# Conditioning phase: the first norm's statistics, modulation and high-half copies are interleaved with the adaptive-weight stream

A Trainium2 kernel in raw Bass, reviewed for correctness before it was run.

## The reference

~~~python
import jax, jax.numpy as jnp
from jax import lax
import numpy as np
D_MODEL = 1024
BATCH = 1
SEQ = 1024
DEPTH = 1
DEC_BATCH = 8
DEC_SEQ = 8
PAST_LEN = 8192
PAGE_SIZE = 128
CONV_DIM = D_MODEL // 2
CONV_W = 3
GLA_HEADS = 4
GLA_DK = D_MODEL // 2
GLA_DV = D_MODEL
GLA_HEAD_K = GLA_DK // GLA_HEADS
GLA_HEAD_V = GLA_DV // GLA_HEADS
GLA_GATE_RANK = 16
GLA_GATE_TAU = 16.0
GLA_CHUNK = 16
PEER_HEADS = 8
PEER_NKEYS = 128
PEER_EXPERTS = PEER_NKEYS * PEER_NKEYS
PEER_QDIM = 256
PEER_HALF = PEER_QDIM // 2
PEER_TOPK = 16
PEER_BLOCK = 128
N_MOD = 6
EPS = 1e-6
IN_SIZES = (CONV_DIM, CONV_DIM, CONV_DIM, GLA_DK, GLA_DK, GLA_DV, GLA_DV, D_MODEL, D_MODEL, GLA_GATE_RANK)
W_IN_COLS = sum(IN_SIZES)
kernel_name = "hybrid_conv_gla_peer_decoder_step"
def rms_norm(x, w):
    x32 = x.astype(jnp.float32)
    y = x32 * lax.rsqrt(jnp.mean(x32 * x32, axis=-1, keepdims=True) + EPS)
    return (y * w.astype(jnp.float32)).astype(x.dtype)
def short_conv(u, buf, w, bias):
    t = u.shape[1]
    full = jnp.concatenate([buf.astype(u.dtype), u], axis=1)
    y = bias + w[CONV_W - 1] * full[:, CONV_W - 1:CONV_W - 1 + t]
    for i in range(CONV_W - 1):
        y = y + w[i] * full[:, i:i + t]
    return y, full[:, t:].astype(buf.dtype)
def gla_chunked(q, k, v, log_a, s0):
    b, t, h, _ = q.shape
    dv = v.shape[-1]
    n_chunks = -(-t // GLA_CHUNK)
    pad = n_chunks * GLA_CHUNK - t
    def prep(a):
        a = jnp.pad(a.astype(jnp.float32), ((0, 0), (0, pad), (0, 0), (0, 0)))
        return a.reshape(b, n_chunks, GLA_CHUNK, h, a.shape[-1]).transpose(1, 0, 3, 2, 4)
    qc, kc, vc, gc = prep(q), prep(k), prep(v), prep(log_a)
    causal = jnp.tril(jnp.ones((GLA_CHUNK, GLA_CHUNK), dtype=bool))[None, None, :, :, None]
    def step(s, inp):
        qi, ki, vi, gi = inp
        cum = jnp.cumsum(gi, axis=2)
        o_inter = jnp.einsum('bhcd,bhde->bhce', qi * jnp.exp(cum), s)
        rel = cum[:, :, :, None, :] - cum[:, :, None, :, :]
        decay = jnp.exp(jnp.where(causal, rel, -jnp.inf))
        scores = jnp.einsum('bhid,bhjd,bhijd->bhij', qi, ki, decay)
        o = o_inter + jnp.einsum('bhij,bhje->bhie', scores, vi)
        last = cum[:, :, -1:, :]
        s_new = jnp.exp(last[:, :, 0, :])[..., None] * s + jnp.einsum('bhjd,bhje->bhde', ki * jnp.exp(last - cum), vi)
        return s_new, o
    s_fin, o = lax.scan(step, s0.astype(jnp.float32), (qc, kc, vc, gc))
    o = o.transpose(1, 0, 3, 2, 4).reshape(b, n_chunks * GLA_CHUNK, h, dv)[:, :t]
    return o, s_fin
def mixer(h, conv_buf, gla_state, w_in, conv_w, conv_b, w_alpha, b_alpha, gla_norm_w, w_proj_a, w_proj_b, w_out):
    bsz, t, _ = h.shape
    points = [int(p) for p in np.cumsum(IN_SIZES)[:-1]]
    bg, cg, hin, q, k, v, r, ga, gb, alow = jnp.split(h @ w_in, points, axis=-1)
    y_conv, new_buf = short_conv(cg * hin, conv_buf, conv_w, conv_b)
    branch_a = (bg * y_conv) @ w_proj_a
    log_a = jax.nn.log_sigmoid((alow @ w_alpha + b_alpha).astype(jnp.float32)) / GLA_GATE_TAU
    qh = q.reshape(bsz, t, GLA_HEADS, GLA_HEAD_K) * (GLA_HEAD_K ** -0.5)
    kh = k.reshape(bsz, t, GLA_HEADS, GLA_HEAD_K)
    vh = v.reshape(bsz, t, GLA_HEADS, GLA_HEAD_V)
    ah = log_a.reshape(bsz, t, GLA_HEADS, GLA_HEAD_K)
    o, s_new = gla_chunked(qh, kh, vh, ah, gla_state)
    o = rms_norm(o.astype(h.dtype), gla_norm_w.reshape(GLA_HEADS, GLA_HEAD_V))
    o = o.reshape(bsz, t, GLA_DV) * jax.nn.silu(r)
    branch_b = o @ w_proj_b
    merged = jax.nn.sigmoid(ga) * branch_a + jax.nn.sigmoid(gb) * branch_b
    return merged @ w_out, new_buf, s_new.astype(gla_state.dtype)
def peer(h, wq, subkeys, u_tab, v_tab):
    b, t, d = h.shape
    n = b * t
    nb = -(-n // PEER_BLOCK)
    tokens = jnp.pad(h.reshape(n, d), ((0, nb * PEER_BLOCK - n), (0, 0))).reshape(nb, PEER_BLOCK, d)
    def block(xb):
        q = (xb @ wq).reshape(PEER_BLOCK, PEER_HEADS, 2, PEER_HALF)
        s = jnp.einsum('thpd,hpkd->thpk', q, subkeys)
        sv, si = lax.top_k(s, PEER_TOPK)
        cand = (sv[:, :, 0, :, None] + sv[:, :, 1, None, :]).reshape(PEER_BLOCK, PEER_HEADS, PEER_TOPK * PEER_TOPK)
        cand_id = (si[:, :, 0, :, None] * PEER_NKEYS + si[:, :, 1, None, :]).reshape(PEER_BLOCK, PEER_HEADS, PEER_TOPK * PEER_TOPK)
        top_v, top_i = lax.top_k(cand, PEER_TOPK)
        expert = jnp.take_along_axis(cand_id, top_i, axis=-1)
        gate = jax.nn.softmax(top_v.astype(jnp.float32), axis=-1).astype(xb.dtype)
        act = jax.nn.gelu(jnp.einsum('thkd,td->thk', u_tab[expert], xb))
        return jnp.einsum('thk,thkd->td', gate * act, v_tab[expert])
    out = lax.map(block, tokens)
    return out.reshape(nb * PEER_BLOCK, d)[:n].reshape(b, t, d)
def decoder_layer(x, c, conv_buf, gla_state, params):
    (n_mix_pre, n_mix_post, n_ffn_pre, n_ffn_post, w_ada, b_ada, w_in, conv_w, conv_b,
     w_alpha, b_alpha, gla_norm_w, w_proj_a, w_proj_b, w_out, peer_wq, peer_subkeys, peer_u, peer_v) = params
    mod = (jax.nn.silu(c) @ w_ada + b_ada)[:, None, :]
    sh1, sc1, g1, sh2, sc2, g2 = jnp.split(mod, N_MOD, axis=-1)
    h = rms_norm(x, n_mix_pre) * (1.0 + sc1) + sh1
    m, new_buf, new_state = mixer(h, conv_buf, gla_state, w_in, conv_w, conv_b, w_alpha, b_alpha,
                                  gla_norm_w, w_proj_a, w_proj_b, w_out)
    x = x + g1 * rms_norm(m, n_mix_post)
    h = rms_norm(x, n_ffn_pre) * (1.0 + sc2) + sh2
    x = x + g2 * rms_norm(peer(h, peer_wq, peer_subkeys, peer_u, peer_v), n_ffn_post)
    return x, new_buf, new_state
def setup_inputs(seed: int = 0) -> dict:
    key = jax.random.key(seed)
    ks = jax.random.split(key, 26)
    def nrm(k, shape, scale):
        return jax.random.normal(k, shape, jnp.float32) * scale
    def gain(k, width):
        return 1.0 + nrm(k, (DEPTH, width), 0.05)
    return {
        'x_prompt': nrm(ks[0], (BATCH, SEQ, D_MODEL), 1.0),
        'x_sample': nrm(ks[1], (DEC_BATCH, DEC_SEQ, D_MODEL), 1.0),
        'c_prompt': nrm(ks[2], (BATCH, D_MODEL), 1.0),
        'c_sample': nrm(ks[3], (DEC_BATCH, D_MODEL), 1.0),
        'state_conv': nrm(ks[4], (DEPTH, DEC_BATCH, CONV_W - 1, CONV_DIM), 1.0),
        'state_gla': nrm(ks[5], (DEPTH, DEC_BATCH, GLA_HEADS, GLA_HEAD_K, GLA_HEAD_V), 1.0),
        'norm_mix_pre': gain(ks[6], D_MODEL),
        'norm_mix_post': gain(ks[7], D_MODEL),
        'norm_ffn_pre': gain(ks[8], D_MODEL),
        'norm_ffn_post': gain(ks[9], D_MODEL),
        'w_ada': nrm(ks[10], (DEPTH, D_MODEL, N_MOD * D_MODEL), 0.5 * D_MODEL ** -0.5),
        'b_ada': nrm(ks[11], (DEPTH, N_MOD * D_MODEL), 0.02),
        'w_in': nrm(ks[12], (DEPTH, D_MODEL, W_IN_COLS), D_MODEL ** -0.5),
        'conv_w': nrm(ks[13], (DEPTH, CONV_W, CONV_DIM), CONV_W ** -0.5),
        'conv_b': nrm(ks[14], (DEPTH, CONV_DIM), 0.02),
        'w_alpha': nrm(ks[15], (DEPTH, GLA_GATE_RANK, GLA_DK), GLA_GATE_RANK ** -0.5),
        'b_alpha': nrm(ks[16], (DEPTH, GLA_DK), 0.1),
        'gla_norm_w': gain(ks[17], GLA_DV),
        'w_proj_a': nrm(ks[18], (DEPTH, CONV_DIM, D_MODEL), CONV_DIM ** -0.5),
        'w_proj_b': nrm(ks[19], (DEPTH, GLA_DV, D_MODEL), GLA_DV ** -0.5),
        'w_out': nrm(ks[20], (DEPTH, D_MODEL, D_MODEL), D_MODEL ** -0.5),
        'peer_wq': nrm(ks[21], (DEPTH, D_MODEL, PEER_HEADS * PEER_QDIM), D_MODEL ** -0.5),
        'peer_subkeys': nrm(ks[22], (DEPTH, PEER_HEADS, 2, PEER_NKEYS, PEER_HALF), PEER_HALF ** -0.5),
        'peer_u': nrm(ks[23], (DEPTH, PEER_EXPERTS, D_MODEL), D_MODEL ** -0.5),
        'peer_v': nrm(ks[24], (DEPTH, PEER_EXPERTS, D_MODEL), PEER_HEADS ** -0.5),
    }
def reference(x_prompt, x_sample, c_prompt, c_sample, state_conv, state_gla,
              norm_mix_pre, norm_mix_post, norm_ffn_pre, norm_ffn_post, w_ada, b_ada,
              w_in, conv_w, conv_b, w_alpha, b_alpha, gla_norm_w, w_proj_a, w_proj_b, w_out,
              peer_wq, peer_subkeys, peer_u, peer_v):
    yp, ys = x_prompt, x_sample
    conv_p, gla_p, conv_s, gla_s = [], [], [], []
    n_prompt = x_prompt.shape[0]
    for l in range(DEPTH):
        params = (norm_mix_pre[l], norm_mix_post[l], norm_ffn_pre[l], norm_ffn_post[l], w_ada[l], b_ada[l],
                  w_in[l], conv_w[l], conv_b[l], w_alpha[l], b_alpha[l], gla_norm_w[l],
                  w_proj_a[l], w_proj_b[l], w_out[l], peer_wq[l], peer_subkeys[l], peer_u[l], peer_v[l])
        buf0 = jnp.zeros((n_prompt, CONV_W - 1, CONV_DIM), state_conv.dtype)
        s0 = jnp.zeros((n_prompt, GLA_HEADS, GLA_HEAD_K, GLA_HEAD_V), state_gla.dtype)
        yp, bp, sp = decoder_layer(yp, c_prompt, buf0, s0, params)
        ys, bs, ss = decoder_layer(ys, c_sample, state_conv[l], state_gla[l], params)
        conv_p.append(bp)
        gla_p.append(sp)
        conv_s.append(bs)
        gla_s.append(ss)
    return (yp, ys, jnp.stack(conv_p), jnp.stack(gla_p), jnp.stack(conv_s), jnp.stack(gla_s))
_drawn_inputs = setup_inputs
def setup_inputs(seed=0):
    import zlib
    import numpy as np
    out = dict(_drawn_inputs(seed))
    spreads = {}
    factors = {'norm_ffn_post': 3.907, 'conv_b': 2.772}
    for name, (base, spread) in spreads.items():
        noise = np.random.default_rng([zlib.crc32(name.encode()), seed]).standard_normal(out[name].shape)
        drawn = base * np.exp(spread * noise) if base else spread * noise
        out[name] = __import__('jax').numpy.asarray(drawn.astype(out[name].dtype))
    for name, factor in factors.items():
        out[name] = (out[name] * factor).astype(out[name].dtype)
    return out
~~~

## The kernel before

This version passed the check below.

Parts that the change does not touch are left out, as marked.

~~~python
import numpy as np
import concourse.bass as bass
from concourse import mybir
from concourse.alu_op_type import AluOpType as ALU
from contextlib import ExitStack
F32 = mybir.dt.float32
F32R = mybir.dt.float32r
BF16 = mybir.dt.bfloat16
U32 = mybir.dt.uint32
ACT = mybir.ActivationFunctionType
AX = mybir.AxisListType
P = 128
D = 1024
KD = D // P
SEQ = 1024
NSEQ, LSEQ = 8, 8
T = SEQ + NSEQ * LSEQ
NC = 1 + NSEQ
NT = -(-T // P)
TAIL = T - (NT - 1) * P
NST = NT - 1 + NSEQ
TB = [(0, 384), (384, 384), (768, 320)]
CC = D // 2 // P
CW = 3
H, DK, DV = 4, 128, 256
RANK = 16
TAU = 16.0
LV = 7
PH, NK, TOPK = 8, 128, 16
HK = PH * TOPK
GR = 32
EPS = 1e-6
LOWEST = -3.0e38
ORDER = (0, 1, NT - 1) + tuple(range(2, NT - 1))
EARLY = 2 * P
LATE = EARLY + NSEQ * LSEQ
NROW = 4
GATE1, GAIN2, SHIFT2, GATE2 = range(NROW)
class Steps:
    def __init__(self, eng, sem, base=0):
        self.eng, self.sem, self.base, self.n = eng, sem, base, 0
    def __call__(self, ins, passed=None):
        self.n += 1
        ins.then_inc(self.sem, 1)
        self.eng.wait_ge(self.sem, self.base + self.n)
        if passed is not None:
            self.eng.sem_inc(passed, 1)
def rows(t):
    return P if t < NT - 1 else TAIL
def col(t):
# ... lines 51 to 71 left out
class Scope:
# ... lines 73 to 82 left out
    def sb(self, name, shape, dt=F32):
        return self.tensors.enter_context(self.nc.sbuf_tensor(f"{self.name}_{name}", shape, dt))
    def ps(self, name, shape):
        return self.tensors.enter_context(self.nc.psum_tensor(f"{self.name}_{name}", shape, F32))
    def sem(self, name):
        self.sems.append(self.nc.alloc_semaphore(f"{self.name}_{name}"))
        return self.sems[-1]
    def block(self):
        return self.engines.enter_context(self.nc.Block())
def project3(nc, banks, w_hi, w_lo, rhs_hi, rhs_lo, nk):
    for bank, (t0, n) in zip(banks, TB):
        for k in range(nk):
            hi, lo = rhs_hi[:, k, t0:t0 + n], rhs_lo[:, k, t0:t0 + n]
            nc.tensor.matmul(bank[:, 0:n], w_hi[:, k, :], hi, start=(k == 0), stop=False)
            nc.tensor.matmul(bank[:, 0:n], w_hi[:, k, :], lo, start=False, stop=False)
            last = nc.tensor.matmul(bank[:, 0:n], w_lo[:, k, :], hi, start=False, stop=(k == nk - 1))
        yield last
def split(nc, pool, hi, lo, raw, high, low, count):
    nc.gpsimd.tensor_copy(hi, raw).then_inc(high, 1)
    pool.wait_ge(high, count)
    nc.gpsimd.tensor_tensor(lo, raw, hi.bitcast(F32), ALU.subtract).then_inc(low, 1)
def norm_squares(nc, act, s, src, sq, ready=None, chunks=range(KD)):
    for k in chunks:
        if ready is not None:
            act.wait_ge(ready, k + 1)
        if k >= 2:
            act.wait_ge(s["summed"], k - 1)
        nc.scalar.activation(sq[:, k % 2, :], src[:, k, :], ACT.Square).then_inc(s["squared"], 1)
def norm_sums(nc, pe, s, ones, sq, banks, chunks=range(KD)):
    for k in chunks:
        pe.wait_ge(s["squared"], k + 1)
        for bank, (t0, n) in zip(banks, TB):
            last = nc.tensor.matmul(bank[:, 0:n], ones[:, :], sq[:, k % 2, t0:t0 + n],
                                    start=(k == 0), stop=(k == KD - 1))
        last.then_inc(s["summed"], 1)
def norm_roots(nc, act, s, banks, root, eps, width=D, base=0):
    for bank, (t0, n) in zip(banks, TB):
        nc.scalar.activation(root[:, t0:t0 + n], bank[:, 0:n], ACT.Ln, bias=eps[:, 0:1],
                             scale=1.0 / width).then_inc(s["logged"], 1)
    act.wait_ge(s["logged"], base + len(TB))
    nc.scalar.activation(root[:, :], root[:, :], ACT.Exp, scale=-0.5).then_inc(s["rooted"], 1)
def norm_sems(sc, tag=""):
    return {n: sc.sem(tag + n) for n in ("squared", "summed", "logged", "rooted")}
def modulate(nc, step, out, src, rstd, tmp, gain, shift, done):
    for k in range(KD):
        if k >= 1:
            step.eng.wait_ge(done, k)
        step(nc.vector.tensor_tensor(tmp[:, :], src[:, k, :], rstd[:, :], ALU.mult))
        for a, b in ((0, EARLY), (LATE, T)):
            nc.vector.tensor_scalar(out[:, k, a:b], tmp[:, a:b], gain[:, k, 0:1], shift[:, k, 0:1],
                                    ALU.mult, ALU.add)
        tail = tmp[:, EARLY:LATE].rearrange("p (s t) -> p s t", s=NSEQ)
        otail = out[:, k, EARLY:LATE].rearrange("p (s t) -> p s t", s=NSEQ)
        step(nc.vector.tensor_tensor(tail, tail, per_sequence(gain[:, k, 1:NC]), ALU.mult))
        nc.vector.tensor_tensor(otail, tail, per_sequence(shift[:, k, 1:NC]), ALU.add).then_inc(done, 1)
def condition_phase(nc, A, G):
    with Scope(nc, "cond") as sc:
        WN = 512
        NL = 6 * D // WN
        NBUF = 3
        h_hi, h_lo = G["h_hi"], G["h_lo"]
        x = sc.sb("x", [P, KD, T])
        w = sc.sb("w", [P, NBUF, KD, WN])
        c = sc.sb("c", [P, KD, NC])
        sc_c = sc.sb("silu_c", [P, KD, NC])
        rows_mod = sc.sb("rows_mod", [NC, 2, WN])
        mod = sc.sb("mod", [P, 6 * KD, NC])
        bias = sc.sb("bias", [P, 6 * KD])
        gains = sc.sb("gains", [P, 4, KD])
        sq = sc.sb("sq", [P, 2, T])
        root = sc.sb("root", [P, T])
        tmp = sc.sb("tmp", [P, T])
        gain, shift, gated = (sc.sb(n, [P, 2, KD, NC]) for n in ("gain", "shift", "gate"))
        lines = sc.sb("lines", [NC, NROW, D])
        row_mm, row_out, kept = (sc.sem(n) for n in "row_mm row_out kept".split())
        small_in, w_in = sc.sem("small_in"), [sc.sem(f"w_in{b}") for b in range(NBUF)]
        sig, silu, w_used, r_out, t_mm, mod_out, own, ready, done, high, low = (sc.sem(n) for n in (
            "sig silu w_used r_out t_mm mod_out own ready done high low").split())
        ns = norm_sems(sc)
        PS = G["PS"]
        x_in = [sc.sem(f"x_in{k}") for k in range(KD)]
        block = sc.block()
        NF = WN // P
        @block.sync
        def _(sp):
            for dst, src in ((c, A["cond"]), (bias, A["ada_bias"]), (gains, A["gains"])):
                sp.dma_start(dst[:], src).then_inc(small_in, 16)
            for n in range(NL):
                if n >= NBUF:
                    sp.wait_ge(w_used, n - NBUF + 1)
                sp.dma_start(w[:, n % NBUF], A["w_ada"][n]).then_inc(w_in[n % NBUF], 16)
                if n < KD:
                    sp.dma_start(x[:, n, :], A["x"][n]).then_inc(x_in[n], 16)
            for q in range(NROW):
                sp.wait_ge(row_out, q + 1)
                sp.dma_start(A["rows"][q], lines[:, q, :]).then_inc(kept, 16)
            for k in range(KD):
                sp.wait_ge(done, k + 1)
                for part in PARTS:
                    sp.dma_start(A["h1"][part.index, :, k, 0:part.n], x[:, k, part.first:part.first + part.n]).then_inc(kept, 16)
            sp.wait_ge(kept, 16 * (NROW + KD * len(PARTS)))
        @block.gpsimd
        def _(pool):
            nc.gpsimd.memset(G["ones"][:, :], 1.0).then_inc(ready, 1)
            nc.gpsimd.memset(G["eps"][:, :], EPS).then_inc(ready, 1)
            nc.gpsimd.memset(G["one"][:, :], 1.0).then_inc(ready, 1)
            nc.gpsimd.memset(G["ident"][:, :], 0.0).then_inc(ready, 1)
            pool.wait_ge(ready, 4)
            nc.gpsimd.affine_select(out=G["ident"][:, :], in_=G["ident"][:, :], compare_op=ALU.not_equal,
                                    fill=1.0, base=0, pattern=[[-1, P]], channel_multiplier=1).then_inc(ready, 1)
            nc.gpsimd.iota(G["iota"][:, :], [[1, P]], base=0, channel_multiplier=0,
                           allow_small_or_imprecise_dtypes=True).then_inc(ready, 1)
            for k in range(KD):
                pool.wait_ge(high, k + 1)
                nc.gpsimd.tensor_tensor(h_lo[:, k, :], x[:, k, :], h_hi[:, k, :].bitcast(F32), ALU.subtract)
        @block.scalar
        def _(act):
            act.wait_ge(small_in, 48)
            nc.scalar.activation(sc_c[:], c[:], ACT.Sigmoid).then_inc(sig, 1)
            for n in range(NL):
                act.wait_ge(w_used, n + 1)
                if n >= 2:
                    act.wait_ge(t_mm, n - 1)
                nc.scalar.activation(rows_mod[:, n % 2, :], PS[0:NC, n % 2, 0:WN], ACT.Copy).then_inc(r_out, 1)
                if 2 <= n < KD + 2:
                    act.wait_ge(x_in[n - 2], 16)
                    norm_squares(nc, act, ns, x, sq, chunks=(n - 2,))
            act.wait_ge(ready, 6)
            act.wait_ge(ns["summed"], KD)
            norm_roots(nc, act, ns, [PS[:, b] for b in (4, 5, 6)], root, G["eps"])
            for q in range(NROW):
                act.wait_ge(row_mm, q + 1)
                first = 2 * (q % 2)
                nc.scalar.activation(lines[:, q, :], PS[0:NC, first:first + 2, :].rearrange("c b d -> c (b d)"),
                                     ACT.Copy).then_inc(row_out, 1)
            for k in range(KD):
                act.wait_ge(done, k + 1)
                nc.scalar.activation(h_hi[:, k, :], x[:, k, :], ACT.Copy).then_inc(high, 1)
        @block.tensor
        def _(pe):
            pe.wait_ge(ready, 6)
            pe.wait_ge(silu, 1)
            def transposes(n):
                pe.wait_ge(r_out, n + 1)
                if n >= 2:
                    pe.wait_ge(mod_out, n - 1)
                for f in range(NF):
                    last = nc.tensor.transpose(PS[:, 2 + n % 2, f * NC:(f + 1) * NC],
                                               rows_mod[:, n % 2, f * P:(f + 1) * P], G["ident"][0:NC, 0:NC])
                last.then_inc(t_mm, 1)
            for n in range(NL):
                pe.wait_ge(w_in[n % NBUF], 16 * (n // NBUF) + 16)
                if n >= 2:
                    pe.wait_ge(r_out, n - 1)
                for k in range(KD):
                    last = nc.tensor.matmul(PS[0:NC, n % 2, 0:WN], sc_c[:, k, :], w[:, n % NBUF, k, :],
                                            start=(k == 0), stop=(k == KD - 1))
                last.then_inc(w_used, 1)
                if n:
                    transposes(n - 1)
                if 3 <= n < KD + 3:
                    norm_sums(nc, pe, ns, G["ones"], sq, [PS[:, b] for b in (4, 5, 6)], chunks=(n - 3,))
            transposes(NL - 1)
            pe.wait_ge(own, 6)
            for q, src in enumerate((gated[:, 0], gain[:, 1], shift[:, 1], gated[:, 1])):
                first = 2 * (q % 2)
                if q >= 2:
                    pe.wait_ge(row_out, q - 1)
                for k in range(KD):
                    last = nc.tensor.transpose(PS[0:NC, first + k // 4, k % 4 * P:(k % 4 + 1) * P], src[:, k, :], G["ident"][:, :])
                last.then_inc(row_mm, 1)
        @block.vector
        def _(dve):
            step = Steps(dve, own)
            dve.wait_ge(sig, 1)
            nc.vector.tensor_tensor(sc_c[:], sc_c[:], c[:], ALU.mult).then_inc(silu, 1)
            dve.wait_ge(small_in, 48)
            for n in range(NL):
                dve.wait_ge(t_mm, n + 1)
                nc.vector.tensor_tensor(mod[:, n * NF:(n + 1) * NF, :],
                                        PS[:, 2 + n % 2, 0:NF * NC].rearrange("p (b c) -> p b c", c=NC),
                                        bias[:, n * NF:(n + 1) * NF][:, :, None].broadcast_to([P, NF, NC]),
                                        ALU.add).then_inc(mod_out, 1)
            dve.wait_ge(mod_out, NL)
            dve.wait_ge(t_mm, NL)
            for n, (at_shift, at_scale, at_gate) in enumerate(((0, 1, 2), (3, 4, 5))):
                seg = lambda q: mod[:, q * KD:(q + 1) * KD, :]
                g = lambda q: gains[:, q, :][:, :, None].broadcast_to([P, KD, NC])
                step(nc.vector.scalar_tensor_tensor(out=gain[:, n], in0=seg(at_scale), scalar=1.0, in1=g(2 * n),
                                                    op0=ALU.add, op1=ALU.mult))
                step(nc.vector.tensor_tensor(gated[:, n], seg(at_gate), g(2 * n + 1), ALU.mult))
                step(nc.vector.tensor_copy(shift[:, n], seg(at_shift)))
            dve.wait_ge(ns["rooted"], 1)
            modulate(nc, step, x, x, root, tmp, gain[:, 0], shift[:, 0], done)
def heads_phase(nc, A, G):
    with Scope(nc, "gla") as sc:
        NW = 6
        NSLOT = 4
        SLOT = (0, 1, 2, 3, 0, 1)
        h_hi, h_lo, PS = G["h_hi"], G["h_lo"], G["PS"]
        w = sc.sb("w", [P, 2, KD, P])
        w_hi, w_lo = sc.sb("w_hi", [P, NSLOT, KD, P], F32R), sc.sb("w_lo", [P, NSLOT, KD, P], F32R)
        lw_hi, lw_lo = sc.sb("lw_hi", [P, KD, RANK], F32R), sc.sb("lw_lo", [P, KD, RANK], F32R)
        low = sc.sb("low", [RANK + 1, NT * P])
        w_alpha = sc.sb("w_alpha", [RANK + 1, H * DK])
        gnorm = sc.sb("gnorm", [P, 2 * H])
        q, k = sc.sb("q", [P, T]), sc.sb("k", [P, T])
        v = sc.sb("v", [P, NT, DV])
        g_hi, g_lo = sc.sb("g_hi", [P, NT, DK], F32R), sc.sb("g_lo", [P, NT, DK], F32R)
        soft = sc.sb("soft", [P, NT, DK])
        w_low = soft[:, 0, :].rearrange("p (k r) -> p k r", k=KD)
        r = sc.sb("r", [P, 2, T])
        o = sc.sb("o", [P, 2, T])
        E = sc.sb("E", [P, 2, LV + 2, P])
        Qc = sc.sb("Qc", [P, 3, P])
        decayed = sc.sb("decayed", [P, 4])
        least = r[:].rearrange("p e t -> p (e t)")[:, 0:NT * DK].rearrange("p (t d) -> p t d", d=DK)
        sT = sc.sb("sT", [P, P])
        kT = sc.sb("kT", [P, P])
        seq_rows = sc.sb("seq_rows", [TAIL, NSEQ])
        S = sc.sb("S", [P, DV])
        Ss = sc.sb("Ss", [P, NSEQ, DV])
        odd = Ss[:].rearrange("p s e -> p (s e)").rearrange("p (n l i) -> p n l i", n=2, i=P)
        Q2 = (sc.sb("Q", [P, LV, P]), odd[:, 0, 0:LV])
        K2 = (sc.sb("K", [P, LV + 1, P]), odd[:, 1, 0:LV + 1])
        sums, pairs = sc.sb("sums", [P, LV + 2, P], F32R), sc.sb("pairs", [P, LV + 1, P])
        sums_s, pairs_s = sc.sb("sums_s", [TAIL, LV + 2, TAIL], F32R), sc.sb("pairs_s", [TAIL, LV + 1, TAIL])
        SUMS, PAIRS = (sums, sums_s), (pairs, pairs_s)
        prod = soft[:, 0:LV + 1, :]
        kTs = E[0:TAIL, 1, 0:NSEQ, :]
        sg = v[:].rearrange("p t e -> p (t e)")[:, 0:2 * T].rearrange("p (e t) -> p e t", e=2)
        flat = soft[:].rearrange("p t d -> p (t d)")[:, 0:T]
        names = ("small_in low_in low_ready low_mm q_mm k_mm q_out k_out z_mm z_min z_abs g_ready v_mm v_out r_mm r_out r_sig "
                 "e_mm e_exp qk s_mm s_red t_mm t_out o_mm o_out st_mm st_out kts st_in st_saved st_free "
                 "sq_ready sums own act_own scaled normed o_free ob_saved high low_part passed lw_high lw_low "
                 "logged rooted masked masks_set g_high").split()
        M = {n: sc.sem(n) for n in names}
# ... lines 320 to 325 left out
        def _(sp):
# ... lines 327 to 333 left out
            for dst, src in ((w_alpha, A["w_alpha"]), (gnorm, A["gla_norm"]),
                             (seq_rows, A["seq_rows"]), (E[:, 0], A["mask_sums"][:, 0]), (pairs, A["mask_pairs"][:, 0]),
                             (E[0:TAIL, 1, :, 0:TAIL], A["mask_sums"][0:TAIL, 1, :, 0:TAIL]),
                             (pairs_s, A["mask_pairs"][0:TAIL, 1, :, 0:TAIL])):
                sp.dma_start(dst[:], src).then_inc(M["small_in"], 16)
            for b in range(2, NW):
                sp.wait_ge(M["low_part"], b - 1)
# ... lines 341 to 344 left out
            def put(i):
# ... lines 346 to 351 left out
                for part in PARTS:
                    sp.dma_start(A["ob"][part.index, :, bass.ds(i, 1), :, 0:part.n], o[:, None, :, part.first:part.first + part.n]).then_inc(M["ob_saved"], 16)
            with sp.Fori(1, H) as i:
                for b in range(4):
# ... lines 356 to 383 left out
        def _(pe):
# ... lines 385 to 395 left out
            with pe.Fori(0, H) as i:
# ... lines 397 to 399 left out
                pe.wait_ge(M["low_part"], NW * i + 2)
                pe.wait_ge(M["rooted"], i + 1)
                for last in project3(nc, [bank(3), bank(4), bank(5)], w_hi[:, 1], w_lo[:, 1], h_hi, h_lo, KD):
                    last.then_inc(M["k_mm"], 1)
# ... lines 404 to 422 left out
                for b in range(2):
# ... lines 424 to 426 left out
                    for last in project3(nc, [bank(3 * b), bank(3 * b + 1), bank(3 * b + 2)], w_hi[:, b], w_lo[:, b],
                                         h_hi, h_lo, KD):
                        last.then_inc(M["r_mm"], 1)
                pe.wait_ge(M["r_out"], 6 * i + 6)
                pe.wait_ge(M["g_ready"], 4 * i + 4)
                def exponents(t, n, kind):
# ... lines 433 to 458 left out
                for t, n, kind in tiles:
                    Q, K = Q2[t % 2], K2[t % 2]
                    pe.wait_ge(M["qk"], 3 * (NT * i + t) + 3)
                    if t >= 1:
                        pe.wait_ge(M["t_out"], NT * i + t)
                    nc.tensor.transpose(PS[:, 5, 0:DK], K[:, LV, :], G["ident"][:, :]).then_inc(M["t_mm"], 1)
                    if t >= 1:
                        pe.wait_ge(M["masked"], NT * i + t)
# ... lines 467 to 503 left out
        def _(act):
            act.sem_inc(M["rooted"], 1)
            act.wait_ge(M["small_in"], 112)
            nc.scalar.activation(sums[:], E[:, 0], ACT.Copy).then_inc(M["masks_set"], 1)
            nc.scalar.activation(sums_s[:], E[0:TAIL, 1, :, 0:TAIL], ACT.Copy).then_inc(M["masks_set"], 1)
            act.wait_ge(M["masks_set"], 2)
            with act.Fori(0, H) as i:
# ... lines 511 to 524 left out
                for t, n, _ in tiles:
                    act.wait_ge(M["v_mm"], NT * i + t + 1 + NT)
                    nc.scalar.activation(v[0:n, t, :], PS[0:n, 3 + t % 3, 0:DV], ACT.Copy).then_inc(M["v_out"], 1)
                    if t == 3:
                        act.wait_ge(M["g_ready"], 4 * i + 2)
                        nc.scalar.activation(g_hi[:, 0:NT - 1, :], soft[:, 0:NT - 1, :], ACT.Copy).then_inc(M["g_high"], 1)
                        nc.scalar.activation(g_hi[0:TAIL, NT - 1, :], soft[0:TAIL, NT - 1, :],
                                             ACT.Copy).then_inc(M["g_high"], 1)
                for b in range(6):
                    act.wait_ge(M["r_mm"], 6 * i + b + 1 + 6)
                    t0, n = TB[b % 3]
                    nc.scalar.activation(r[:, b // 3, t0:t0 + n], PS[:, b, 0:n], ACT.Copy).then_inc(M["r_out"], 1)
                def exps(t, n, kind):
                    act.wait_ge(M["e_mm"], NT * i + t + 1)
# ... lines 539 to 541 left out
                    dst = E[:, t % 2].rearrange("p (b l) i -> p b l i", l=3)[:, :, :, 0:n]
                    nc.scalar.activation(dst, src, ACT.Exp).then_inc(M["e_exp"], 1)
                def output(t, n, kind):
                    act.wait_ge(M["o_mm"], NT * i + t + 1)
                    if t == 0:
                        act.wait_ge(M["o_free"], i + 1)
                    nc.scalar.activation(o[:, :, col(t):col(t) + n],
                                         PS[:, 6, 0:2 * P].rearrange("p (e i) -> p e i", e=2)[:, :, 0:n],
                                         ACT.Copy).then_inc(M["o_out"], 1)
                exps(*tiles[0])
                exps(*tiles[1])
                for t, n, kind in tiles:
                    if t >= 1:
                        output(*tiles[t - 1])
                        act.wait_ge(M["st_mm"], NST * i + t)
                    act.wait_ge(M["t_mm"], NT * i + t + 1)
                    nc.scalar.activation(kT[0:n, :], PS[0:n, 5, 0:DK], ACT.Copy).then_inc(M["t_out"], 1)
                    if t + 2 < NT:
                        exps(*tiles[t + 2])
# ... lines 561 to 570 left out
        def _(dve):
            dve.wait_ge(M["small_in"], 112)
            nc.vector.memset(low[:, :], 1.0).then_inc(M["own"], 1)
            dve.wait_ge(M["own"], 1)
            dve.wait_ge(M["low_mm"], 1)
            for b, (t0, n) in enumerate(TB):
                last = nc.vector.tensor_copy(low[0:RANK, t0:t0 + n], PS[0:RANK, b, 0:n])
            last.then_inc(M["low_ready"], 1)
            OWN = 4
            with dve.Fori(0, H) as i:
# ... lines 581 to 593 left out
                for gg, low_z, _, _ in parts:
                    nc.vector.scalar_tensor_tensor(out=gg, in0=gg, scalar=-1.0 / TAU, in1=low_z, op0=ALU.mult,
                                                   op1=ALU.add).then_inc(M["g_ready"], 1)
                dve.wait_ge(M["g_high"], 2 * i + 2)
                for gg, _, hi, lo in parts:
                    nc.vector.tensor_tensor(lo, gg, hi.bitcast(F32), ALU.subtract).then_inc(M["g_ready"], 1)
                dve.wait_ge(M["g_ready"], 4 * i + 4)
                def decay(t, n, kind):
# ... lines 602 to 607 left out
                    nc.vector.tensor_tensor(Q[:, :, 0:n], Et[:, 0:LV, 0:n],
                                            q[:, None, tok].broadcast_to([P, LV, n]), ALU.mult).then_inc(M["qk"], 1)
                    nc.vector.tensor_tensor(K[:, 0:LV, 0:n], Et[:, 0:LV, 0:n],
                                            k[:, None, tok].broadcast_to([P, LV, n]), ALU.mult).then_inc(M["qk"], 1)
                    nc.vector.tensor_tensor(Qc[:, t % 3, 0:n], Et[:, LV, 0:n], q[:, tok], ALU.mult)
                    nc.vector.tensor_tensor(K[:, LV, 0:n], Et[:, LV + 1, 0:n], k[:, tok], ALU.mult).then_inc(M["qk"], 1)
                def state(t, n, kind):
# ... lines 615 to 617 left out
                    else:
                        dve.wait_ge(M["st_out"], NST * i + t)
                        nc.vector.scalar_tensor_tensor(out=S[:, :], in0=S[:, :], scalar=decayed[:, t % 4:t % 4 + 1],
                                                       in1=PS[:, 7, 0:DV], op0=ALU.mult,
                                                       op1=ALU.add).then_inc(M["st_out"], 1)
                decay(*tiles[0])
                dve.wait_ge(M["st_free"], i + 1)
                decay(*tiles[1])
                for t, n, kind in tiles:
# ... lines 627 to 635 left out
                    nc.vector.tensor_reduce(sT[0:n, 0:n], prod[0:n, :, 0:n].rearrange("p l i -> p i l"), AX.X,
                                            ALU.add).then_inc(M["s_red"], 1)
                    if t >= 1:
                        state(*tiles[t - 1])
# ... lines 640 to 646 left out
                for s in range(NSEQ):
                    dve.wait_ge(M["st_mm"], NST * i + NT + s)
                    nc.vector.scalar_tensor_tensor(out=Ss[:, s, :], in0=Ss[:, s, :],
                                                   scalar=Et[:, LV, (s + 1) * LSEQ - 1:(s + 1) * LSEQ],
                                                   in1=PS[:, 7 if s % 2 else 4, 0:DV], op0=ALU.mult,
                                                   op1=ALU.add).then_inc(M["st_out"], 1)
                dve.wait_ge(M["rooted"], i + 2)
                for e in range(2):
                    step(nc.vector.tensor_tensor(o[:, e, :], o[:, e, :], flat, ALU.mult))
# ... lines 656 to 662 left out
BLOCKS = ((0, 3), (3, 6), (6, 9))
BT = 4
FRONT = 4
# ... lines 666 to 674 left out
PARTS = [Part(i, a, b) for i, (a, b) in enumerate(BLOCKS)]
class Stream:
# ... lines 677 to 682 left out
    def bring(self, sp, i):
        if i < len(self.sources):
            if i >= self.raws:
                sp.wait_ge(self.low, i - self.raws + 1)
            src = self.sources[i]
            sp.dma_start(self.raw[:, i % self.raws, 0:src.shape[1]], src).then_inc(self.landed[i % self.raws], 16)
    def make_high(self, nc, act, i):
        if i < len(self.sources):
            nk = self.sources[i].shape[1]
            act.wait_ge(self.landed[i % self.raws], 16 * (i // self.raws) + 16)
            if i >= self.pairs:
                act.wait_ge(self.used, i - self.pairs + 1)
            nc.scalar.activation(self.hi[:, i % self.pairs, 0:nk], self.raw[:, i % self.raws, 0:nk], ACT.Copy).then_inc(self.high, 1)
    def make_low(self, nc, pool, i):
        if i < len(self.sources):
            nk = self.sources[i].shape[1]
            pool.wait_ge(self.high, i + 1)
            nc.gpsimd.tensor_tensor(self.lo[:, i % self.pairs, 0:nk], self.raw[:, i % self.raws, 0:nk],
                                    self.hi[:, i % self.pairs, 0:nk].bitcast(F32), ALU.subtract).then_inc(self.low, 1)
    def start(self, nc, sp=None, act=None, pool=None):
        for i in range(self.pairs):
            if sp is not None:
# ... lines 705 to 709 left out
    def product(self, nc, pe, i, out, x, between):
        nk = self.sources[i].shape[1]
        w_hi, w_lo = self.hi[:, i % self.pairs], self.lo[:, i % self.pairs]
        pe.wait_ge(self.low, i + 1)
        for k in range(nk):
            pe.wait_ge(x.low, x.lows(k))
            nc.tensor.matmul(out, w_hi[:, k, :], x.hi[:, k, :], start=(k == 0), stop=False)
            nc.tensor.matmul(out, w_hi[:, k, :], x.lo[:, k, :], start=False, stop=False)
# ... lines 718 to 721 left out
class Halves:
    def __init__(self, sc, tag, chunks, n, source, group, slots=2):
        self.groups, self.group, self.slots, self.source = chunks // group, group, slots, source
        self.raw = sc.sb(f"{tag}_raw", [P, slots, group, n])
# ... lines 726 to 730 left out
    def fetch(self, sp, g):
        if g >= self.slots:
            sp.wait_ge(self.low, g - self.slots + 1)
        sp.dma_start(self.raw[:, g % self.slots], self.source(g)).then_inc(self.landed[g % self.slots], 16)
    def make_high(self, nc, act, g):
        here = slice(g * self.group, (g + 1) * self.group)
        act.wait_ge(self.landed[g % self.slots], 16 * (g // self.slots + 1))
        nc.scalar.activation(self.hi[:, here, :], self.raw[:, g % self.slots], ACT.Copy).then_inc(self.high, 1)
    def make_low(self, nc, dve, g):
        here = slice(g * self.group, (g + 1) * self.group)
        dve.wait_ge(self.high, g + 1)
        nc.vector.tensor_tensor(self.lo[:, here, :], self.raw[:, g % self.slots], self.hi[:, here, :].bitcast(F32),
                                ALU.subtract).then_inc(self.low, 1)
class Gather:
    NUV, NZ, ND, NH, AHEAD = 10, 3, 4, 6, 4
# ... lines 746 to 790 left out
    def spread(self, pe, upto):
        nc, M, PS = self.nc, self.M, self.PS
        for s in self.steps("pe", 2 * upto if isinstance(upto, int) else int(2 * upto), 2 * T):
# ... lines 794 to 796 left out
            if s == 0:
                pe.wait_ge(M["ready"], 2)
            if c == 0 and f == 0:
                pe.wait_ge(self.h_in[g % self.NH], 48 * (g // self.NH) + 48)
# ... lines 801 to 806 left out
        if self.at["pe"] == 2 * T and upto >= T:
            for e in range(2):
                self.summed(pe, T // BT - 1, e)
    def summed(self, pe, q, e):
        nc, M, PS = self.nc, self.M, self.PS
        u = self.tokens[BT * q][0]
# ... lines 813 to 824 left out
    def gelu(self, act, upto):
        nc, M = self.nc, self.M
        for n in self.steps("act", upto):
            u = self.tokens[n][0]
            if n % BT == BT - 1:
                q = n // BT
                act.wait_ge(M["summed"], q + 1)
                if q >= self.ND:
                    act.wait_ge(M["weighed"], q - self.ND + 1)
# ... lines 834 to 838 left out
    def emptied(self, act, u):
        m = rows(ORDER[u])
        act.wait_ge(self.M["v_mm"], self.before[u + 1] // BT)
        if u:
            act.wait_ge(self.M["y_saved"], 16 * u)
        self.nc.scalar.activation(self.y[0:m, :], self.PS[0:m, 2:4, :].rearrange("p b d -> p (b d)"), ACT.Copy).then_inc(self.M["y_out"], 1)
    def dots(self, dve, upto):
        nc, M, PS = self.nc, self.M, self.PS
        for n in self.steps("dve", upto):
# ... lines 848 to 859 left out
            if e == BT - 1:
                dve.wait_ge(M["dotted"], 2 * n + 2)
                nc.vector.tensor_tensor(self.pre[:, d, :], self.halves[:, d, 0, :], self.halves[:, d, 1, :],
                                        ALU.add).then_inc(M["summed"], 1)
        if self.at["dve"] == T and upto >= T:
            self.weigh(dve, T // BT - 1)
# ... lines 866 to 904 left out
def mix_phase(nc, A, G, part, gat, w, w0, a_in, lo, hi):
    with Scope(nc, f"mix{part.index}") as sc:
        n, NP = part.n, part.prompt
        PS = G["PS"]
        h = Halves(sc, "h", KD, n, lambda g: A["h1"][part.index, :, 4 * g:4 * g + 4, 0:n], 4)
        NJ, NCONV = 3 * CC + 2 * KD, 3 * CC
# ... lines 911 to 926 left out
        def _(sp):
            for g in range(h.groups):
                h.fetch(sp, g)
            for dst, src in ((taps, A["conv_w"]), (cbias, A["conv_b"]), (past, A["conv_state"])):
                sp.dma_start(dst[:], src).then_inc(small_in, 16)
            if w0 == 0:
                w.start(nc, sp=sp)
            gat.turn(sp, turns.before())
            for j in range(NJ):
                gat.turn(sp, turns.upto(j))
                w.bring(sp, w0 + j + w.pairs)
                if j >= NCONV and (j - NCONV) % 2:
                    d = (j - NCONV) // 2
                    sp.wait_ge(a_out, acts(j))
                    sp.dma_start(A["sig"][part.index, d, :, :, 0:n], sig[:, d % 2]).then_inc(s_saved[d % 2], 16)
            if part.samples:
                sp.wait_ge(tails, CC)
                sp.dma_start(A["out_conv_s"], last_s[:]).then_inc(kept, 16)
                sp.wait_ge(kept, 16)
            if part.index == len(BLOCKS) - 1:
                sp.wait_ge(tails, CC)
                sp.dma_start(A["out_conv_p"], carry[:]).then_inc(kept, 16)
                sp.wait_ge(kept, 16)
            for b in range(2):
                sp.wait_ge(s_saved[b], 16 * KD // 2)
# ... lines 952 to 969 left out
        def _(act):
# ... lines 971 to 975 left out
            for j in range(NJ):
                gat.gelu(act, turns.upto(j))
                if by_act(j):
                    act.wait_ge(w.used, w0 + j + 1)
                    if j < NCONV:
                        if j:
                            act.wait_ge(v_out, vecs(j - 2))
                        nc.scalar.activation(cg[:, :], bank(j), ACT.Copy).then_inc(a_out, 1)
                    else:
                        d, q = divmod(j - NCONV, 2)
                        if d >= 2 and q == 0:
                            act.wait_ge(s_saved[d % 2], 16 * (d // 2))
                        nc.scalar.activation(sig[:, d % 2, q, :], bank(j), ACT.Sigmoid).then_inc(a_out, 1)
                w.make_high(nc, act, w0 + j + w.pairs)
        @block.vector
# ... lines 991 to 1031 left out
class Resident:
    def __init__(self, sc, tag, chunks, n, raw):
        self.chunks, self.raw = chunks, raw
        self.hi, self.lo = sc.sb(f"{tag}_hi", [P, chunks, n], F32R), sc.sb(f"{tag}_lo", [P, chunks, n], F32R)
# ... lines 1036 to 1038 left out
    def make_high(self, nc, act):
        nc.scalar.activation(self.hi[:], self.raw[:], ACT.Copy).then_inc(self.high, 1)
    def make_low(self, nc, dve):
        dve.wait_ge(self.high, 1)
        nc.vector.tensor_tensor(self.lo[:], self.raw[:], self.hi[:].bitcast(F32), ALU.subtract).then_inc(self.low, 1)
def merge_phase(nc, A, G, part, gat, w, w0, a_in, lo, hi):
    with Scope(nc, f"merge{part.index}") as sc:
# ... lines 1046 to 1048 left out
        NJ = 2 * KD
# ... lines 1050 to 1058 left out
        def _(sp):
            def gates(d):
                if d >= 2:
                    sp.wait_ge(done, d - 1)
                sp.dma_start(sig[:, d % 2], A["sig"][part.index, d, :, :, 0:n]).then_inc(sig_in[d % 2], 16)
            for g in range(o.groups):
# ... lines 1065 to 1119 left out
def out_phase(nc, A, G, part, gat, w, w0, m_rows, lo, hi):
    with Scope(nc, f"out{part.index}") as sc:
# ... lines 1122 to 1126 left out
        NQ = D // WC
        NJ = NQ * nt
# ... lines 1129 to 1191 left out
def norm_phase(nc, A, G, part, gat, m_rows, lo, hi):
    with Scope(nc, f"norm{part.index}") as sc:
        PS, nt = G["PS"], len(part.tiles)
        R = part.rows
# ... lines 1196 to 1209 left out
        NJ = 3 * nt
# ... lines 1211 to 1331 left out
def keys_phase(nc, A, G, part, gat, w, w0, best, place, lo, hi):
    with Scope(nc, f"keys{part.index}") as sc:
# ... lines 1334 to 1344 left out
        N = 2 * PH
        NJ = N + 2
# ... lines 1347 to 1447 left out
def pick_phase(nc, A, G, part, gat, best, place, lo, hi):
    with Scope(nc, f"pick{part.index}") as sc:
# ... lines 1450 to 1462 left out
        OPS, PARTS_OF = 19, 8
        NJ = PARTS_OF * nt + 2
# ... lines 1465 to 1562 left out
def last_phase(nc, A, G, gat):
    with Scope(nc, "fin") as sc:
# ... lines 1565 to 1577 left out
        R = [rows(t) for t in ORDER]
# ... lines 1579 to 1668 left out
SHARES = (94, 50, 38, 42, 90, 100)
def hybrid_decoder(nc, A):
    with Scope(nc, "all") as top:
        G = {"PS": top.ps("PS", [P, 8, 512])}
# ... lines 1673 to 1754 left out
_OUTS = {"out_y": (NT, P, D), "out_conv_p": (P, CC, CW - 1), "out_conv_s": (P, CC, NSEQ, CW - 1),
         "out_gla_p": (H, DK, DV), "out_gla_s": (H, DK, NSEQ, DV)}
NB, MOST = len(PARTS), max(part.n for part in PARTS)
_SCRATCH = {"ob": (NB, P, H, 2, MOST), "h1": (NB, P, KD, MOST), "rows": (NROW, NC, D), "sig": (NB, KD, P, 2, MOST),
            "merged": (NB, P, KD, MOST), "x2": (NT, P, D), "h2": (NT, P, KD, P), "pieces": (NT, 3, P, D), "y": (NT, P, D)}
def kernel(**inputs):
# ... lines 1761 to 1764 left out
    for name, a in arrange(inputs).items():
        arrays[f"in_{name}"] = a
        A[name] = nc.dram_tensor(f"in_{name}", a.shape, F32, kind="ExternalInput").ap()
    for name, shape in _OUTS.items():
        A[name] = nc.dram_tensor(name, shape, F32, kind="ExternalOutput").ap()
    for name, shape in _SCRATCH.items():
        A[name] = nc.dram_tensor(f"scratch_{name}", shape, BF16 if name == "pieces" else F32, kind="Internal").ap()
# ... lines 1772 to 1783 left out
~~~

## The change

The change shortens the conditioning phase by overlapping the first norm and modulation of `x` with the twelve `w_ada` trips. All `x` chunks are fetched right after the first weight block, squared and summed during the first three trips, and the roots are taken in the third. Once four trips have produced the first shift and scale, the vector engine modulates one chunk per later trip. The scalar engine makes the matching `h_hi` chunk one trip behind. The remaining gains and gates are formed at the end, and a new semaphore `rows_ready` releases the row transposes.

~~~diff
--- before.py
+++ after.py
@@ -122,10 +122,10 @@
     act.wait_ge(s["logged"], base + len(TB))
     nc.scalar.activation(root[:, :], root[:, :], ACT.Exp, scale=-0.5).then_inc(s["rooted"], 1)
 def norm_sems(sc, tag=""):
     return {n: sc.sem(tag + n) for n in ("squared", "summed", "logged", "rooted")}
-def modulate(nc, step, out, src, rstd, tmp, gain, shift, done):
-    for k in range(KD):
+def modulate(nc, step, out, src, rstd, tmp, gain, shift, done, chunks=range(KD)):
+    for k in chunks:
         if k >= 1:
             step.eng.wait_ge(done, k)
         step(nc.vector.tensor_tensor(tmp[:, :], src[:, k, :], rstd[:, :], ALU.mult))
         for a, b in ((0, EARLY), (LATE, T)):
@@ -155,10 +155,10 @@
         gain, shift, gated = (sc.sb(n, [P, 2, KD, NC]) for n in ("gain", "shift", "gate"))
         lines = sc.sb("lines", [NC, NROW, D])
         row_mm, row_out, kept = (sc.sem(n) for n in "row_mm row_out kept".split())
         small_in, w_in = sc.sem("small_in"), [sc.sem(f"w_in{b}") for b in range(NBUF)]
-        sig, silu, w_used, r_out, t_mm, mod_out, own, ready, done, high, low = (sc.sem(n) for n in (
-            "sig silu w_used r_out t_mm mod_out own ready done high low").split())
+        sig, silu, w_used, r_out, t_mm, mod_out, own, ready, done, high, low, rows_ready = (sc.sem(n) for n in (
+            "sig silu w_used r_out t_mm mod_out own ready done high low rows_ready").split())
         ns = norm_sems(sc)
         PS = G["PS"]
         x_in = [sc.sem(f"x_in{k}") for k in range(KD)]
         block = sc.block()
@@ -170,17 +170,18 @@
             for n in range(NL):
                 if n >= NBUF:
                     sp.wait_ge(w_used, n - NBUF + 1)
                 sp.dma_start(w[:, n % NBUF], A["w_ada"][n]).then_inc(w_in[n % NBUF], 16)
-                if n < KD:
-                    sp.dma_start(x[:, n, :], A["x"][n]).then_inc(x_in[n], 16)
-            for q in range(NROW):
-                sp.wait_ge(row_out, q + 1)
-                sp.dma_start(A["rows"][q], lines[:, q, :]).then_inc(kept, 16)
+                if n == 0:
+                    for k in range(KD):
+                        sp.dma_start(x[:, k, :], A["x"][k]).then_inc(x_in[k], 16)
             for k in range(KD):
                 sp.wait_ge(done, k + 1)
                 for part in PARTS:
                     sp.dma_start(A["h1"][part.index, :, k, 0:part.n], x[:, k, part.first:part.first + part.n]).then_inc(kept, 16)
+            for q in range(NROW):
+                sp.wait_ge(row_out, q + 1)
+                sp.dma_start(A["rows"][q], lines[:, q, :]).then_inc(kept, 16)
             sp.wait_ge(kept, 16 * (NROW + KD * len(PARTS)))
         @block.gpsimd
         def _(pool):
             nc.gpsimd.memset(G["ones"][:, :], 1.0).then_inc(ready, 1)
@@ -196,29 +197,33 @@
                 pool.wait_ge(high, k + 1)
                 nc.gpsimd.tensor_tensor(h_lo[:, k, :], x[:, k, :], h_hi[:, k, :].bitcast(F32), ALU.subtract)
         @block.scalar
         def _(act):
+            def raise_chunk(k):
+                act.wait_ge(done, k + 1)
+                nc.scalar.activation(h_hi[:, k, :], x[:, k, :], ACT.Copy).then_inc(high, 1)
             act.wait_ge(small_in, 48)
             nc.scalar.activation(sc_c[:], c[:], ACT.Sigmoid).then_inc(sig, 1)
             for n in range(NL):
                 act.wait_ge(w_used, n + 1)
                 if n >= 2:
                     act.wait_ge(t_mm, n - 1)
                 nc.scalar.activation(rows_mod[:, n % 2, :], PS[0:NC, n % 2, 0:WN], ACT.Copy).then_inc(r_out, 1)
-                if 2 <= n < KD + 2:
-                    act.wait_ge(x_in[n - 2], 16)
-                    norm_squares(nc, act, ns, x, sq, chunks=(n - 2,))
-            act.wait_ge(ready, 6)
-            act.wait_ge(ns["summed"], KD)
-            norm_roots(nc, act, ns, [PS[:, b] for b in (4, 5, 6)], root, G["eps"])
+                for k in range(4 * n, 4 * n + 4) if n < 2 else ():
+                    act.wait_ge(x_in[k], 16)
+                    norm_squares(nc, act, ns, x, sq, chunks=(k,))
+                if n == 2:
+                    act.wait_ge(ready, 6)
+                    act.wait_ge(ns["summed"], KD)
+                    norm_roots(nc, act, ns, [PS[:, b] for b in (4, 5, 6)], root, G["eps"])
+                if n >= 5:
+                    raise_chunk(n - 5)
+            raise_chunk(NL - 5)
             for q in range(NROW):
                 act.wait_ge(row_mm, q + 1)
                 first = 2 * (q % 2)
                 nc.scalar.activation(lines[:, q, :], PS[0:NC, first:first + 2, :].rearrange("c b d -> c (b d)"),
                                      ACT.Copy).then_inc(row_out, 1)
-            for k in range(KD):
-                act.wait_ge(done, k + 1)
-                nc.scalar.activation(h_hi[:, k, :], x[:, k, :], ACT.Copy).then_inc(high, 1)
         @block.tensor
         def _(pe):
             pe.wait_ge(ready, 6)
             pe.wait_ge(silu, 1)
@@ -239,12 +244,12 @@
                                             start=(k == 0), stop=(k == KD - 1))
                 last.then_inc(w_used, 1)
                 if n:
                     transposes(n - 1)
-                if 3 <= n < KD + 3:
-                    norm_sums(nc, pe, ns, G["ones"], sq, [PS[:, b] for b in (4, 5, 6)], chunks=(n - 3,))
+                if 1 <= n < 3:
+                    norm_sums(nc, pe, ns, G["ones"], sq, [PS[:, b] for b in (4, 5, 6)], chunks=range(4 * n - 4, 4 * n))
             transposes(NL - 1)
-            pe.wait_ge(own, 6)
+            pe.wait_ge(rows_ready, 1)
             for q, src in enumerate((gated[:, 0], gain[:, 1], shift[:, 1], gated[:, 1])):
                 first = 2 * (q % 2)
                 if q >= 2:
                     pe.wait_ge(row_out, q - 1)
@@ -256,25 +261,38 @@
             step = Steps(dve, own)
             dve.wait_ge(sig, 1)
             nc.vector.tensor_tensor(sc_c[:], sc_c[:], c[:], ALU.mult).then_inc(silu, 1)
             dve.wait_ge(small_in, 48)
+            seg = lambda q: mod[:, q * KD:(q + 1) * KD, :]
+            g = lambda q: gains[:, q, :][:, :, None].broadcast_to([P, KD, NC])
+            def gained(n, at_scale):
+                step(nc.vector.scalar_tensor_tensor(out=gain[:, n], in0=seg(at_scale), scalar=1.0, in1=g(2 * n),
+                                                    op0=ALU.add, op1=ALU.mult))
+            def gates(n, at_gate):
+                step(nc.vector.tensor_tensor(gated[:, n], seg(at_gate), g(2 * n + 1), ALU.mult))
+            def shifted(n, at_shift):
+                step(nc.vector.tensor_copy(shift[:, n], seg(at_shift)))
+            FIRST = 2 * D // WN
             for n in range(NL):
+                if n >= FIRST:
+                    modulate(nc, step, x, x, root, tmp, gain[:, 0], shift[:, 0], done, chunks=(n - FIRST,))
                 dve.wait_ge(t_mm, n + 1)
                 nc.vector.tensor_tensor(mod[:, n * NF:(n + 1) * NF, :],
                                         PS[:, 2 + n % 2, 0:NF * NC].rearrange("p (b c) -> p b c", c=NC),
                                         bias[:, n * NF:(n + 1) * NF][:, :, None].broadcast_to([P, NF, NC]),
                                         ALU.add).then_inc(mod_out, 1)
+                if n == FIRST - 1:
+                    dve.wait_ge(mod_out, FIRST)
+                    shifted(0, 0)
+                    gained(0, 1)
+                    dve.wait_ge(ns["rooted"], 1)
             dve.wait_ge(mod_out, NL)
             dve.wait_ge(t_mm, NL)
-            for n, (at_shift, at_scale, at_gate) in enumerate(((0, 1, 2), (3, 4, 5))):
-                seg = lambda q: mod[:, q * KD:(q + 1) * KD, :]
-                g = lambda q: gains[:, q, :][:, :, None].broadcast_to([P, KD, NC])
-                step(nc.vector.scalar_tensor_tensor(out=gain[:, n], in0=seg(at_scale), scalar=1.0, in1=g(2 * n),
-                                                    op0=ALU.add, op1=ALU.mult))
-                step(nc.vector.tensor_tensor(gated[:, n], seg(at_gate), g(2 * n + 1), ALU.mult))
-                step(nc.vector.tensor_copy(shift[:, n], seg(at_shift)))
-            dve.wait_ge(ns["rooted"], 1)
-            modulate(nc, step, x, x, root, tmp, gain[:, 0], shift[:, 0], done)
+            gates(0, 2)
+            shifted(1, 3)
+            gained(1, 4)
+            gates(1, 5)
+            dve.sem_inc(rows_ready, 1)
 def heads_phase(nc, A, G):
     with Scope(nc, "gla") as sc:
         NW = 6
         NSLOT = 4
~~~

## The check

The check is the build for the chip, then a run in the instruction-level simulator with its race detector on. The run must end, and the outputs must be finite and agree with the reference within bounds. The ways it can end:

A. it passes
B. a data race: two accesses to the same memory (SBUF, PSUM or DRAM) that nothing orders, a PSUM bank conflict among them
C. a semaphore race: a wait that different increments can meet, or an increment or clear that is not ordered with a wait and can change what the wait sees
D. deadlock or hang: instructions wait on each other for ever, whether the build finds the cycle, the simulator stops, or the run times out
E. NaN or inf turns up in an output or on the way
F. wrong values: finite, but they differ from the reference by more than the check allows
G. a read of memory that was never written or still holds another tile's data, or an access out of bounds
H. the build refuses the kernel: no space, an operand or instruction that the hardware rules do not allow, or a check of the builder such as low-precision accumulation
I. the chip stops the program with an error

## The review, before the run

Constants: NL = 12, NBUF = 3, KD = 8, NF = 4, FIRST = 4.

**Deadlock: scalar against tensor engine.**
- Scalar trip 0 squares chunks 0..3. Chunks 2 and 3 wait for `summed` 1 and 2, which come from tensor trip 1.
- Tensor trip 1 needs `r_out` >= 1 for `transposes(0)`. The scalar engine raises that before its squares.
- Scalar trip 1 squares chunks 4..7 and needs `summed` up to 6. Tensor trip 1 gives 4 and trip 2 gives 5..8.
- Tensor trip 2 needs `r_out` >= 2, which scalar trip 1 raises before its squares.
- Scalar trip 2 waits for `summed` >= 8, and nothing in tensor trips 0..2 waits on scalar trip 2. No cycle.

**Deadlock: vector engine.**
- `dve.wait_ge(ns["rooted"], 1)` sits at the end of vector trip 3 and is met by scalar trip 2. The first tensor wait on that vector trip's `mod_out` (>= 4) is in `transposes(5)`, tensor trip 6.
- Chunk k is modulated at vector trip 4+k, after `t_mm` >= 4+k. That needs scalar trip 3+k. `raise_chunk(k)` runs at scalar trip 5+k, after that trip's `r_out`.
- The last, `raise_chunk(NL - 5)`, is chunk 7 and waits for `done` >= 8 from vector trip 11, which needs only scalar trip 10. All eight chunks are covered once.

**Sync engine.** The `h1` stores now precede the `rows` stores. Neither row transposes nor line copies wait on a store, and `lines` has one slot per row. The final count is still 16·(4 + 8·3).

**Modulation inputs.** Trips 0..3 fill `mod[:, 0:16]`, exactly segments 0 and 1. `dve.wait_ge(mod_out, FIRST)` precedes `shifted(0, 0)` and `gained(0, 1)`, and `step` waits for both. Segments 2..5 are read only after `mod_out` >= 12, with the old indices.

**In-place `x`.** Squares read `x`, then modulation overwrites it. All eight squares pass through `squared`, `summed` >= 8 and `rooted` before the first vector write. Sync and scalar engines read chunk k after `done` >= k+1. The gpsimd engine reads it after `high` >= k+1.

**`tmp` and `sq`.** `modulate` still waits for `done` >= k before reusing `tmp`; the interleaved `mod` add does not touch it. `sq[:, k % 2]` is rewritten after `summed` >= k-1, so chunk k-2 is consumed.

**PSUM.** Weight products use banks 0 and 1, transposes 2 and 3, norm sums 4..6. The norm group stays open across other groups, but the Trainium skill's PSUM page confines the clear of a first matmul to its own bank. `norm_roots` reads 4..6 while later work uses 0..3. Row transposes reuse 0..3 after `rows_ready`. The vector engine reaches that after `mod_out` >= 12, and `transposes(11)` already waited for `r_out` >= 12.

**`rows_ready`, the place deserving least trust.** It is raised by `dve.sem_inc(rows_ready, 1)`, a sequencer increment. The skill's PSUM page warns that such an increment alone does not signal completion. Here every producer (`gates`, `shifted`, `gained`) goes through `step`, which waits on `own` for that instruction. All four tensors are therefore complete. The old `own >= 6` would have been wrong now, because modulation also counts on `own`, and it was replaced.

**Other semaphores.** `own` and `done` are raised by the vector engine only, `x_in[k]` once each, and `w_in` keeps its slot schedule. `kept` is waited on only at its total. The names string and the unpacking both hold twelve entries.

**Space, shapes, numerics.** No tensor was added or resized. `for k in range(...) if n < 2 else ():` is valid Python. The arithmetic per element is unchanged, `eps` is guarded by `ready` >= 6, and the default `chunks=range(KD)` keeps the old `modulate` call form valid.

Chances: A 93%, B 2%, C 1%, D 2%, E 0.3%, F 0.7%, G 0.3%, H 0.5%, I 0.2%.

Forecast: A

## The result

The version passed the check. It also gave the right result on a Trainium2 chip.

## Which parts matter

Each of these was run through the same check:

- the change without its part at lines 207 to 212 (from `if 2 <= n < KD + 2:`) of the kernel before: deadlocked ("DeadlockException: Deadlock detected! / simulate(): machine quiescent with 53 timeline(s) still parked — deadlock: /   core 0 I-137: parked on SemWait { wait: SyncWait { sync_type: semaphore, id: 118, ant_name: Some("cond_high"), wait_mode: sem_ge_imm, wait_value: Some(1), wait_reg: None }, receive_overhead_ns: 35 }")

## Why

The pass rests on the scalar and tensor engines agreeing on when squares are made and summed. The run with one part left out bears on this point but does not isolate it, because that part also holds every call that raises `high`.

**Squares against sums.** In the new version the scalar engine squares chunks 0..3 in trip 0 and 4..7 in trip 1 (`for k in range(4 * n, 4 * n + 4) if n < 2 else ():`). Each trip's squares follow its `r_out` copy. The tensor engine sums 0..3 in trip 1 and 4..7 in trip 2 (`if 1 <= n < 3:`). What each square needs from the tensor engine, `w_used` of an earlier trip and from chunk 2 on an earlier sum, therefore stands before the sum that waits for that square.

**The run with a part left out.** Without the part at 207 to 212, the old scalar lines stay, the tensor engine keeps its new schedule, and no `raise_chunk` call remains. At least two faults follow.
- In tensor trip 1, `norm_sums` waits for `squared` >= 1. The first supplier is scalar trip 2, because of `if 2 <= n < KD + 2:`. Before its square, scalar trip 2 waits at `act.wait_ge(w_used, n + 1)` for 3. The third `w_used` comes from the matmuls of tensor trip 2, which stand after the sums of trip 1. Tensor waits for scalar and scalar waits for tensor.
- The old closing loop that raised `high` is removed elsewhere in the change, so nothing raises `high`. The gpsimd `pool.wait_ge(high, k + 1)` with k = 0 then has no supplier.

The tool message names `cond_high` with `wait_value: Some(1)`, the gpsimd wait. It is one of 53 parked timelines, and either fault would leave it parked. The first fault comes from counting trips in the code.

**Vector against scalar.** `dve.wait_ge(ns["rooted"], 1)` stands after the add of vector trip 3. The roots are issued in scalar trip 2, which needs `summed` >= 8 from tensor trip 2. Chunk k is modulated in vector trip 4 + k and copied in scalar trip 5 + k, or after the last trip for chunk 7, so `done` never depends on the scalar trip that waits for it.

**Modulation inputs.** Four trips of NF = 4 columns fill `mod[:, 0:16]`, which is segments 0 and 1 of KD = 8. `dve.wait_ge(mod_out, FIRST)` orders those writes before `shifted(0, 0)` and `gained(0, 1)`. With FIRST one smaller, segment 1 would be read half written (not run).

**In-place `x`.** Vector writes to `x` start after `rooted`, which needs `summed` >= KD, so all squares have read the original chunks. Later readers wait for `done` or `high`.

**Release of the row transposes.** `own` now counts two steps before modulation and two more per chunk, so it reaches 6 after chunk 1. Keeping `pe.wait_ge(own, 6)` would have let the transposes start before the second gain, the second shift and the gates existed (not run). `rows_ready` follows `gates(1, 5)` instead. `dve.sem_inc(rows_ready, 1)` is safe because each producer passes through `step`, which waits for that instruction's own increment.

**PSUM.** The sums hold banks 4 to 6 open while products and transposes use 0 to 3. The Trainium skill's PSUM page limits a first matmul's clear to the bank it writes, so the open groups keep their sums.

The evidence does not settle whether the new order is faster, nor which wait in the run with the part left out parked first.

## On a chip

The version also gave the right result on a Trainium2 chip, which is the reported result of that run and no more. Nothing shown gives a time on the chip, so whether the overlap shortens the phase stays open.

## The review in hindsight

The forecast was right. The deciding step was the trip count of scalar against tensor engine: "Scalar trip 0 squares chunks 0..3. Chunks 2 and 3 wait for `summed` 1 and 2, which come from tensor trip 1." The run with that scalar part left out deadlocked, which fits this count but does not prove it, since `high` also had no supplier there. The review closed the point with numbers.

The remark that the old `own >= 6` "would have been wrong now" also holds by count: 2 steps before modulation plus 2 for each of the first two chunks make 6.

One detail is true as written but is not the tightest bound. The review ties the `rooted` wait of vector trip 3 to `mod_out` >= 4 and `transposes(5)`. The add that raises the fourth `mod_out` stands before that wait, so the first increment held back is the fifth, needed by `transposes(6)` in tensor trip 7. The slack is one trip larger than that wait suggests and the conclusion is unaffected.

The review gave `rows_ready` the least trust. The trip count points also at the paired schedules of squares and sums, where moving the tensor engine's sums without the scalar engine's squares closes a cycle. The run does not separate that cycle from the missing raise of `high`.

## What to carry to other kernels

When work is moved to other trips of a software pipeline, write down for each semaphore the trip that raises it and the trip that waits, on both engines. Moving the consumer without the producer can close a cycle, as the trip count for the version with the scalar part left out shows. Check also that every semaphore still has a supplier after a loop has moved. If a counting semaphore gains new increments, recheck every fixed threshold on it, and put a bare sequencer increment only after waits that cover the instructions it stands for, or after a drain.
